# A change to a kernel

A Trainium2 kernel in Tile for eight cores. Each change is traced through the code before it is run; then its result is given, and at the end why.

## The inputs

From the reference program:

~~~python
D_MODEL = 2048
BATCH = 1
SEQ = 1024
DEPTH = 1
D_MIX = D_MODEL
RWKV_W = D_MIX // 2
HGRN_W = D_MIX - RWKV_W
RWKV_HEAD = 64
RWKV_HEADS = RWKV_W // RWKV_HEAD
HGRN_EXPAND = 128
HGRN_HEADS = HGRN_W // HGRN_EXPAND
HGRN_DV = HGRN_W // HGRN_HEADS
DECAY_LORA = 96
A_LORA = 96
CHUNK = 64
NORM_EPS = 1e-6
LNX_EPS = 64e-5
N_RWKV_COLS = 4 * RWKV_W + DECAY_LORA + A_LORA
N_HGRN_COLS = 4 * HGRN_W
N_IN = N_RWKV_COLS + N_HGRN_COLS
kernel_name = "hymba_rwkv7_hgrn2_layer"
_first_inputs = setup_float32
_narrow_inputs = setup_float32
_drawn_inputs = setup_float32
def setup_float32(seed: int = 0) -> dict:
    key = jax.random.key(0)
    ks = jax.random.split(key, 20)
    f32 = jnp.float32
    nrm = lambda k, s, sc: (jax.random.normal(k, s, f32) * sc)
    return {
        "x": nrm(ks[0], (BATCH, SEQ, D_MODEL), 1.0),
        "norm_g": 1.0 + nrm(ks[1], (DEPTH, D_MODEL), 0.02),
        "w_in": nrm(ks[2], (DEPTH, D_MODEL, N_IN), D_MODEL ** -0.5),
        "mu": jax.random.uniform(ks[3], (DEPTH, N_RWKV_COLS), f32, 0.0, 1.0),
        "w0": jax.random.uniform(ks[4], (DEPTH, RWKV_W), f32, -4.0, 0.0),
        "w2": nrm(ks[5], (DEPTH, DECAY_LORA, RWKV_W), 0.1),
        "a0": nrm(ks[6], (DEPTH, RWKV_W), 0.1),
        "a2": nrm(ks[7], (DEPTH, A_LORA, RWKV_W), 0.1),
        "k_k": 0.85 + nrm(ks[8], (DEPTH, RWKV_W), 0.02),
        "k_a": 1.0 + nrm(ks[9], (DEPTH, RWKV_W), 0.02),
        "r_k": nrm(ks[10], (DEPTH, RWKV_HEADS, RWKV_HEAD), 0.1),
        "lnx_w": 1.0 + nrm(ks[11], (DEPTH, RWKV_W), 0.02),
        "lnx_b": nrm(ks[12], (DEPTH, RWKV_W), 0.01),
        "hgrn_norm_g": 1.0 + nrm(ks[13], (DEPTH, HGRN_W), 0.02),
        "lb_param": nrm(ks[14], (DEPTH + 1, HGRN_W), 0.1),
        "w_out": nrm(ks[15], (DEPTH, D_MIX, D_MODEL), D_MIX ** -0.5),
        "final_g": 1.0 + nrm(ks[16], (D_MODEL,), 0.02),
    }
def setup_float32(seed=0):
    import zlib
    import numpy as np
    out = dict(_first_inputs(seed))
    spreads = {}
    factors = {'a0': 4.554,
     'k_k': 8.0,
     'k_a': 8.0,
     'lnx_w': 8.0,
     'lnx_b': 8.0,
     'hgrn_norm_g': 7.459,
     'final_g': 2.899}
    for name, (base, spread) in spreads.items():
        noise = np.random.default_rng([zlib.crc32(name.encode()), seed]).standard_normal(out[name].shape)
        drawn = base * np.exp(spread * noise) if base else spread * noise
        out[name] = __import__('jax').numpy.asarray(drawn.astype(out[name].dtype))
    for name, factor in factors.items():
        out[name] = (out[name] * factor).astype(out[name].dtype)
    return out
def setup_float32(seed=0):
    out = dict(_narrow_inputs(seed))
    wider = {'k_k': 11.39,
     'k_a': 3.76,
     'lnx_w': 5.09,
     'lnx_b': 10.34,
     'hgrn_norm_g': 4.25,
     'final_g': 3.26}
    for name, times in wider.items():
        mean = out[name].mean()
        out[name] = (mean + times * (out[name] - mean)).astype(out[name].dtype)
    return out
def setup_float32(seed=0):
    import zlib
    import numpy as np
    out = dict(_drawn_inputs(seed))
    spreads = {}
    factors = {}
    for name, (base, spread) in spreads.items():
        noise = np.random.default_rng([zlib.crc32(name.encode()), seed]).standard_normal(out[name].shape)
        drawn = base * np.exp(spread * noise) if base else spread * noise
        out[name] = __import__('jax').numpy.asarray(drawn.astype(out[name].dtype))
    for name, factor in factors.items():
        out[name] = (out[name] * factor).astype(out[name].dtype)
    return out
def setup_inputs():
    return {k: jnp.asarray(v).astype(jnp.bfloat16) for k, v in setup_float32(0).items()}
~~~

## The kernel

This version passes the check below. Parts that the changes do not touch are left out, as marked.

~~~python
from contextlib import ExitStack
from concourse import mybir
import concourse.bass as bass
from concourse.libnrt import (
    PhysicalAddress,
    get_dma_mask_from_physical,
    logical_to_physical_core_id,
)
from concourse.kernels.custom_comms.mesh import (
    tile_mesh_allgather_device,
    tile_mesh_alltoall_device,
)
F32 = mybir.dt.float32
BF = mybir.dt.bfloat16
AF = mybir.ActivationFunctionType
OP = mybir.AluOpType
RG = [list(range(8))]
ALL = ("core_a", "core_b", "hbm")
RK_COLS = 4096 + 192
NORM_EPS = 1e-6
LNX_EPS = 64e-5
C_W = 0.6065306597126334
def input_shard_spec():
    return {
        "w0": (None, ALL),
        "w2": (None, None, ALL),
        "a0": (None, ALL),
        "a2": (None, None, ALL),
        "k_k": (None, ALL),
        "k_a": (None, ALL),
        "r_k": (None, ALL, None),
        "lnx_w": (None, ALL),
        "lnx_b": (None, ALL),
        "hgrn_norm_g": (None, ALL),
        "lb_param": (None, ALL),
        "w_out": (None, None, ALL),
        "final_g": (ALL,),
    }
def kernel(tc, ins, outs):
    nc = tc.nc
    V, A, G, T, S = nc.vector, nc.scalar, nc.gpsimd, nc.tensor, nc.sync
    pid = nc.partition_id()
    x, w_in, out = ins["x"], ins["w_in"], outs[0]
    NS = mybir.DependencyInfo(mybir.DependencyClass.NoSync, mybir.DependencyReason.SCHED_ONLY)
    SY = mybir.DependencyInfo(mybir.DependencyClass.Sync, mybir.DependencyReason.DATA)
    with ExitStack() as es:
        cp = es.enter_context(tc.sbuf_pool(name="const", bufs=1))
        pp = es.enter_context(tc.psum_pool(name="psum", bufs=1))
        def C(shape, dt, name):
            return cp.tile(shape, dt, name=name)
        def H(shape, dt, name, bufs=1, tag=None):
            return hp.tile(shape, dt, name=name, tag=tag or name, bufs=bufs)
        def P(shape, dt, name, tag):
            return pp.tile(shape, dt, name=name, tag=tag, bufs=2)
        yr0 = C([128, 8192], BF, "yr0")
        wo = C([128, 16, 256], BF, "wo")
        xres = C([128, 8, 256], BF, "xres")
        fg = C([128, 256], BF, "fg")
        def flat(t):
            return t[:].rearrange("p a b -> p (a b)")
        xs = yr0[:, 0:2048]
        for g in range(2):
            S.dma_start(out=xs[32 * g : 32 * g + 32, :], in_=x[0, bass.ds(pid * 32 + 256 * g, 32), :])
        A.dma_start(out=xs[64:128, :], in_=x[0, bass.ds(pid * 64 + 512, 64), :])
        A.preload_act_table_set("exp_and_others")
        xe = C([48, 128], BF, "xe")
        for e, row in enumerate(((pid * 32 + 1023) % 1024, pid * 32 + 255, pid * 64 + 511)):
            G.dma_start(out=xe[16 * e : 16 * e + 16, :], in_=x[0, bass.ds(row, 1), :].rearrange("o (k p) -> (o k) p", p=128))
        ngr = C([18, 128], BF, "ngr")
        V.memset(ngr[:], 0.0)
        A.dma_start(out=ngr[0:16, :], in_=ins["norm_g"][0, :].rearrange("(k p) -> k p", p=128))
        A.dma_start(out=ngr[16:18, 0:96], in_=ins["mu"][0, 4096:4288].rearrange("(j c) -> j c", c=96))
        ws = [C([128, 16, 128], BF, f"ws{j}") for j in range(8)]
        w_v = w_in[0].rearrange("(k p) c -> p k c", p=128)
        def load_w(j):
            base = j * 1024 if j < 4 else RK_COLS + (j - 4) * 1024
            return S.dma_start(out=ws[j][:], in_=w_v[:, :, bass.ds(pid * 128 + base, 128)])
        wl = flat(wo).rearrange("p (k c) -> p k c", k=16)
        S.dma_start(out=wl, in_=w_in[0, :, 4096:4352].rearrange("(k p) c -> p k c", p=128))
        load_w(1)
        prow = C([32, 128], BF, "prow")
        V.memset(prow[:], 0.0)
        mu = ins["mu"][0, :]
        A.dma_start(out=prow[0:4, :], in_=mu[0:4096].rearrange("(j c) -> j c", c=1024)[:, bass.ds(pid * 128, 128)])
        ploads = [(prow[i : i + 1, :], ins[n][:, :]) for i, n in ((6, "w0"), (7, "a0"), (8, "k_k"), (9, "k_a"), (11, "lnx_w"), (12, "lnx_b"), (13, "hgrn_norm_g"))]
        ploads.append((prow[10:11, :], ins["r_k"].rearrange("a b c -> a (b c)")))
        ploads.append((prow[14:16, :], ins["lb_param"][:, :]))
        w2s = C([96, 128], BF, "w2s")
        a2s = C([96, 128], BF, "a2s")
        ploads += [(w2s[:], ins["w2"][0]), (a2s[:], ins["a2"][0])]
        def sel(ap, pattern, base, cm, op=OP.is_ge, fill=0.0):
            return G.affine_select(ap, ap, pattern, op, fill, base=base, channel_multiplier=cm)
        def grp(ap, g, lo, hi):
            ng = 128 // g
            n = ap.shape[1] // ng
            sel(ap, [[-g, ng], [0, n]], -lo, 1)
            return sel(ap, [[g, ng], [0, n]], hi - 1, -1)
        ident = C([128, 128], BF, "ident")
        G.memset(ident[:], 0.0)
        sel(ident[:], [[-1, 128]], 0, 1, OP.not_equal, 1.0)
        identb = ident[:].unsqueeze(1)
        for d_, s_ in ploads[0:6]:
            G.dma_start(out=d_, in_=s_)
        on128 = C([128, 128], BF, "on128")
        V.memset(on128[:], 1.0 / 128)
        later = C([128, 8], F32, "later")
        V.memset(later[:], 1.0)
        V.memset(later[:, 0:1], 0.0)
        nhalf = C([128, 1], F32, "nhalf")
        V.memset(nhalf[:], -0.5)
        cb = C([128, 4], F32, "cb")
        for i_, v_ in enumerate((5.545177444479562, LNX_EPS, NORM_EPS, 40.0)):
            V.memset(cb[:, i_ : i_ + 1], v_)
        sq = yr0[:, 2048:4096]
        ssq = C([128, 3], F32, "ssq")
        sq_i = A.activation(sq[:, 0:1024], xs[:, 0:1024], AF.Square, accum_out=ssq[:, 0:1])
        for d_, s_ in ploads[6:]:
            S.dma_start(out=d_, in_=s_)
        V.scalar_tensor_tensor(sq[:, 1024:2048], xs[:, 1024:2048], 1.0, xs[:, 1024:2048], OP.mult, OP.mult, accum_out=ssq[:, 2:3])
        V.tensor_tensor(ssq[:, 1:2], ssq[:, 0:1], ssq[:, 2:3], OP.add)
        V.tensor_scalar(ssq[:, 1:2], ssq[:, 1:2], 1.0 / 2048, NORM_EPS, OP.mult, OP.add)
        rs0 = C([128, 1], F32, "rs0")
        G.tensor_tensor(rs0[:], ssq[:, 1:2], nhalf[:, 0:1], OP.pow)
        par = C([128, 34], F32, "par")
        ppg = P([128, 18], BF, "ppg", "rg")
        T.transpose(ppg[:], ngr[:], ident[0:18, 0:18])
        V.tensor_copy(par[:, 16:34], ppg[:])
        V.tensor_scalar(sq, xs, rs0[:, 0:1], None, OP.mult)
        pxe = P([128, 48], BF, "pxe", "proj")
        T.transpose(pxe[:], xe[:], ident[0:48, 0:48])
        xet = C([128, 3, 16], BF, "xet")
        V.tensor_copy(xet[:], pxe[:].rearrange("p (e k) -> p e k", e=3))
        sqe = C([128, 48], BF, "sqe")
        V.tensor_tensor(sqe[:], xet[:].rearrange("p e k -> p (e k)"), xet[:].rearrange("p e k -> p (e k)"), OP.mult)
        pse = P([128, 48], F32, "pse", "proj")
        T.matmul(pse[:], lhsT=on128[:], rhs=sqe[:], start=True, stop=True)
        rse = C([128, 3], F32, "rse")
        V.reduce_sum(rse[:], pse[:].rearrange("p (e k) -> p e k", e=3), axis=mybir.AxisListType.X)
        V.tensor_scalar(rse[:], rse[:], 1.0 / 16, NORM_EPS, OP.mult, OP.add)
        G.tensor_tensor(rse[:], rse[:], nhalf[:].to_broadcast([128, 3]), OP.pow)
        V.tensor_tensor(rse[:, 0:1], rse[:, 0:1], later[:, bass.ds(pid, 1)], OP.mult)
        V.tensor_tensor(xet[:], xet[:], rse[:].unsqueeze(2).to_broadcast([128, 3, 16]), OP.mult)
        hne = C([128, 3, 16], BF, "hne")
        V.tensor_tensor(hne[:], xet[:], par[:, 16:32].unsqueeze(1).to_broadcast([128, 3, 16]), OP.mult)
        hn = flat(xres)
        hn0 = hn[:, 0:1024].rearrange("p (g k j) -> p g k j", g=2, k=16)
        hn1 = hn[:, 1024:2048].rearrange("p (k j) -> p k j", k=16)
        pts = []
        for kq in range(4):
            pt = P([128, 4, 128], BF, "pt", "inv" if kq % 2 else "hg")
            pts.append(pt)
            for k in range(4):
                T.transpose(pt[:, k, :], sq[:, 128 * (4 * kq + k) : 128 * (4 * kq + k) + 128], ident[:])
            ng = par[:, 16 + 4 * kq : 20 + 4 * kq]
            if kq == 1:
                for k in range(4):
                    A.activation(
                        hn0[:, :, 4 + k, :], pt[:, k, 0:64].rearrange("p (g j) -> p g j", g=2), AF.Copy, scale=ng[:, k : k + 1],
                    )
                continue
            hn_i = V.tensor_tensor(
                hn0[:, :, 4 * kq : 4 * kq + 4, :].rearrange("p g k j -> p k g j"),
                pt[:, :, 0:64].rearrange("p k (g j) -> p k g j", g=2),
                ng.unsqueeze(2).unsqueeze(3).to_broadcast([128, 4, 2, 32]), OP.mult,
            )
        for kq in range(4):
            i_ = V.tensor_tensor(
                hn1[:, 4 * kq : 4 * kq + 4, :], pts[kq][:, :, 64:128],
                par[:, 16 + 4 * kq : 20 + 4 * kq].unsqueeze(2).to_broadcast([128, 4, 64]), OP.mult,
            )
            tc.add_manual_dep(i_.ins, hn_i.ins.name, NS, reason="the first half goes first")
            hn1_i = i_
        hna_t = [cp.tile([128, 8256], BF, name=f"hna{h}") for h in range(2)]
        hna0 = hna_t[0][:, 0:8192].rearrange("p (g r k j) -> p g r k j", g=2, r=8, k=16)
        hna1 = hna_t[1][:, 0:8192].rearrange("p (r k j) -> p r k j", r=8, k=16)
        def gather(dst, src, stream):
            tile_mesh_allgather_device(tc, dst, src, "R P F -> S P R F", replica_groups=RG, stream=stream)
        for g in range(2):
            gather(hna0[:, g].rearrange("p r k j -> p r (k j)"), hn0[:, g].rearrange("p k j -> p (k j)"), g)
        ld = load_w(0)
        tc.add_manual_dep(ld.ins, hn1_i.ins.name, SY, reason="the gathers go first")
        lor = C([96, 2, 131], BF, "lor")
        V.memset(lor[:], 0.0)
        for ty in range(2):
            pl = P([128, 131], F32, "pl", "rg")
            for o, r in (
                (pl[0:96, 0:66].rearrange("p (g j) -> p g j", g=2)[:, :, 1:33], lambda k: hn0[:, :, k, :]),
                (pl[0:96, 67:131], lambda k: hn1[:, k, :]),
                (pl[0:96, 0:99].rearrange("p (e j) -> p e j", e=3)[:, :, 0], lambda k: hne[:, :, k]),
            ):
                for k in range(16):
                    T.matmul(o, lhsT=wl[:, k, 96 * ty : 96 * ty + 96], rhs=r(k), start=k == 0, stop=k == 15)
            lraw = C([96, 131], BF, f"lraw{ty}")
            A.activation(lraw[:], pl[0:96, :], AF.Copy)
            d = lor[:, ty, 1:131]
            V.tensor_tensor(d, lraw[:, 0:130], lraw[:, 1:131], OP.subtract)
            lor_i = V.scalar_tensor_tensor(d, d, par[0:96, 32 + ty : 33 + ty], lraw[:, 1:131], OP.mult, OP.add)
            if ty == 0:
                A.activation(d, d, AF.Tanh)
        lora = yr0[0:96, 4096:6192].rearrange("p (r a t) -> p r a t", r=8, a=2)
        gather(lora.rearrange("p r a t -> p r (a t)"), lor[:].rearrange("p a t -> p (a t)"), 2)
        def full(name, v, dt=BF):
            t = C([128, 128], dt, name)
            i_ = G.memset(t[:], v)
            tc.add_manual_dep(i_.ins, lor_i.ins.name, SY, reason="the gathers go first")
            return t
        bd1 = full("bd1", 1.0)
        sel(bd1[:], [[-64, 2], [0, 64]], 0, 1)
        sel(bd1[:], [[64, 2], [0, 64]], 63, -1)
        m_lt = full("m_lt", 1.0)
        sel(m_lt[:], [[1, 128]], -1, -1)
        m_tt1 = full("m_tt1", 0.0)
        G.memset(m_tt1[:].rearrange("p (g j) -> p g j", j=2)[:, :, 1], 1.0)
        grp(m_tt1[:], 2, 0, 1)
        sel(m_tt1[:], [[-1, 128]], 0, 1, OP.not_equal, 1.0)
        LEVELS = (2, 4, 8, 16, 32, 64)
        m_p, p1b = {}, {}
        for m in LEVELS:
            m_p[m] = C([128, 64], BF, f"m_p{m}")
            i_ = G.memset(m_p[m][:], 1.0)
            tc.add_manual_dep(i_.ins, lor_i.ins.name, SY, reason="the gathers go first")
            grp(m_p[m][:], 2 * m, m, 2 * m)
            sel(m_p[m][:], [[-2 * m, 64 // m], [-1, m]], 0, 1, OP.not_equal, 1.0)
            p1b[m] = C([128, 8, 128], BF, f"p1_{m}")
            i_ = V.tensor_copy(p1b[m][:], identb.to_broadcast([128, 8, 128]))
            tc.add_manual_dep(i_.ins, hn_i.ins.name, NS, reason="the norm goes first")
        bd64 = C([128, 128], BF, "bd64")
        V.tensor_scalar(bd64[:], bd1[:], 1.0 / 64, None, OP.mult)
        cen = C([128, 128], BF, "cen")
        V.tensor_tensor(cen[:], ident[:], bd64[:], OP.subtract)
        zer = C([128, 128], BF, "zer")
        V.memset(zer[:], 0.0)
# ... lines 233 to 242 left out
        for j in (2, 5, 6, 4, 3, 7):
            ld = load_w(j)
            tc.add_manual_dep(ld.ins, lor_i.ins.name, SY, reason="the gathers go first")
        hn1_go = G.tensor_copy(hn1[0:1, 0, 0:1], hn1[0:1, 0, 0:1])
        tc.add_manual_dep(hn1_go.ins, ld.ins.name, SY, reason="the sections go first")
        gather(hna1.rearrange("p r k j -> p r (k j)"), hn1.rearrange("p k j -> p (k j)"), 3)
        scr = C([1, 1], BF, "scr")
        hn1_in = G.tensor_copy(scr[:], hna_t[1][0:1, 0:1])
        m_h = {}
        for m in (8, 4):
            m_h[m] = C([128, 128], BF, f"m_h{m}")
            ms = G.memset(m_h[m][:], 0.0)
            if m == 8:
                tc.add_manual_dep(ms.ins, lor_i.ins.name, SY, reason="the gathers go first")
            else:
                tc.add_manual_dep(ms.ins, mask_i.ins.name, NS, reason="in order")
            G.memset(m_h[m][:].rearrange("p (g j) -> p g j", j=2 * m)[:, :, m : 2 * m], 1.0)
            mask_i = grp(m_h[m][:], 2 * m, 0, m)
        m_d4 = C([128, 128], BF, "m_d4")
        ms = G.memset(m_d4[:], 1.0)
        tc.add_manual_dep(ms.ins, mask_i.ins.name, NS, reason="in order")
        grp(m_d4[:], 4, 0, 4)
        sel(m_d4[:], [[1, 128]], 0, -1)
        ppar = P([128, 32], BF, "ppar", "rg")
        ppar_i = T.transpose(ppar[:], prow[:], ident[0:32, 0:32])
        V.tensor_copy(par[:, 0:16], ppar[:, 0:16])
        der = C([128, 16], F32, "der")
        V.tensor_scalar(der[:, 0:4], par[:, 0:4], -1.0, 1.0, OP.mult, OP.add)
        V.tensor_scalar(der[:, 4:6], par[:, 6:8], 0.5, None, OP.mult)
        V.tensor_scalar(der[:, 6:7], par[:, 9:10], 0.5, None, OP.mult)
        V.tensor_scalar(der[:, 7:8], par[:, 9:10], -0.5, 1.0, OP.mult, OP.add)
        V.tensor_tensor(der[:, 11:12], par[:, 14:15], par[:, 15:16], OP.subtract)
        phase_a = []
        phase_a.append(A.activation(der[:, 12:13], der[:, 11:12], AF.Tanh, scale=0.5))
        V.tensor_scalar(der[:, 13:14], der[:, 12:13], -0.5, 0.5, OP.mult, OP.add)
        V.tensor_scalar(der[:, 14:15], der[:, 12:13], 0.5, 0.5 + 2.4e-7, OP.mult, OP.add)
        def pc(i):
            return par[:, i : i + 1]
        def dc(i):
            return der[:, i : i + 1]
        lw_h = [C([128, 4, 129], F32, f"lw{h}") for h in range(2)]
        ta_h = [C([128, 512], BF, f"ta{h}") for h in range(2)]
        lw_aff = []
        for h in range(2):
            pw = P([128, 512], F32, "pw", "hg")
            pa = P([128, 512], F32, "pa", "hg")
            for ps, w_, ty in ((pw, w2s, 0), (pa, a2s, 1)):
                for g in range(2 - h):
                    lo, n_ = (67, 64) if h else (1 + 33 * g, 32)
                    T.matmul(ps[:, 256 * g : 256 * g + 8 * n_], lhsT=w_[:], rhs=lora[:, :, ty, lo : lo + n_], start=True, stop=True)
            V.memset(lw_h[h][:, :, 0:1], 0.0)
            lwv = lw_h[h][:, :, 1:129]
            phase_a.append(A.activation(lwv, pw[:].rearrange("p (b t) -> p b t", b=4), AF.Tanh, scale=0.5, bias=dc(4)))
            lw_aff.append(V.tensor_scalar(lwv, lwv, 0.5, 0.5, OP.mult, OP.add))
            phase_a.append(A.activation(ta_h[h][:], pa[:], AF.Tanh, scale=0.5, bias=dc(5)))
        pre6 = A.preload_act_table_set("natural_log_exp_and_others")
        for a_ in phase_a:
            tc.add_manual_dep(pre6.ins, a_.ins.name, NS, reason="act table order")
        exps = []
        def act(*a, **k):
            i_ = A.activation(*a, **k)
            if a[2] in (AF.Exp, AF.Ln):
                exps.append(i_)
                tc.add_manual_dep(i_.ins, pre6.ins.name, NS, reason="act table order")
            return i_
        hp = es.enter_context(tc.sbuf_pool(name="half", bufs=1, reuse_waits="tile"))
        late = [
            (wo[:], ins["w_out"][0].rearrange("(k p) c -> p k c", p=128)),
            (xres[:], x[0].rearrange("(n t) d -> t n d", t=128)[:, :, bass.ds(pid * 256, 256)]),
            (fg[:], ins["final_g"][:].unsqueeze(0).to_broadcast([128, 256])),
        ]
        for d_, s_ in late:
            ld = S.dma_start(out=d_, in_=s_)
            tc.add_manual_dep(ld.ins, hn1_in.ins.name, SY, reason="the gathers go first")
# ... lines 317 to 323 left out
        def v4(ap):
            return ap.rearrange("p (b t) -> p b t", b=4)
        def proj(h, j):
            ps = P([128, 512], F32, "proj", "proj")
            if h == 0 and j == 1:
                for g in range(2):
                    for k in range(16):
                        mm_i = T.matmul(
                            ps[:, 256 * g : 256 * g + 256], lhsT=ws[j][:, k, :], rhs=hna0[:, g, :, k, :], start=k == 0, stop=k == 15
                        )
                    if g == 0:
                        tc.add_manual_dep(ppar_i.ins, mm_i.ins.name, NS, reason="the projection goes first")
                return ps
            for k in range(16):
                rhs = hna1[:, :, k, :] if h else hna0[:, :, :, k, :].rearrange("p g r j -> p (g r) j")
                T.matmul(ps[:], lhsT=ws[j][:, k, :], rhs=rhs, start=k == 0, stop=k == 15)
            return ps
        def mixed(h, j):
            ps = proj(h, j)
            mp = H([128, 513], BF, "mp", 2)
            first = h == 0
            if h == 0:
                V.memset(mp[:, 0:1], 0.0)
            else:
                V.tensor_copy(mp[:, 0:1], carry[:, j : j + 1])
            cp_i = act(mp[:, 1:513], ps[:], AF.Copy, scale=pc(j))
            if first and j != 1:
                tc.add_manual_dep(cp_i.ins, phase_a[-1].ins.name, NS, reason="lora first")
            if h == 0:
                cy_i = V.tensor_copy(carry[:, j : j + 1], mp[:, 512:513])
            o = H([128, 512], BF, f"mx{j}")
            st_i = V.scalar_tensor_tensor(o[:], ps[:], dc(j), mp[:, 0:512], OP.mult, OP.add)
            return o
        def sigm(o, z):
            e_ = H([128, 512], F32, "sg", 2)
            zc = H([128, 512], BF, "tmp", 2)
            V.tensor_scalar(zc[:], z[:], -40.0, None, OP.max)
            act(e_[:], zc[:], AF.Exp, scale=-1.0)
            act(e_[:], e_[:], AF.Ln, bias=1.0)
            act(o[:], e_[:], AF.Exp, scale=-1.0)
        def tokmajor(src, dst, tag):
            pt = P([128, 4, 128], BF, "ptk", tag)
            for b in range(4):
                T.transpose(pt[:, b, :], src[:, 128 * b : 128 * b + 128], ident[:])
            act(dst, pt[:], AF.Copy)
        def rwkv(h):
            R = {}
            lw, ta = lw_h[h], ta_h[h]
            gc = H([128, 4, 129], F32, "gc")
            V.tensor_tensor_scan(
                gc[:].rearrange("p b t -> p (b t)"), scm1[:].rearrange("p b t -> p (b t)"),
                lw[:].rearrange("p b t -> p (b t)"), 0.0, OP.mult, OP.add,
            )
            wr = H([128, 3, 4], F32, "wr", 2)
            act(wr[:, 0, :], gc[:, :, 64], AF.Exp, scale=-C_W)
            gd = lw
            V.tensor_tensor(gd[:], gc[:], gc[:, :, 64:65].to_broadcast([128, 4, 129]), OP.subtract)
            act(wr[:, 1, :], gd[:, :, 128], AF.Exp, scale=-C_W)
            V.tensor_tensor(wr[:, 2, 0:3], wr[:, 1, 0:3], wr[:, 0, 1:4], OP.mult)
# ... lines 383 to 390 left out
            kkr = H([128, 512], BF, "kkr")
            V.tensor_scalar(kkr[:], kx[:], pc(8), None, OP.mult)
            ksq = H([128, 512], BF, "tmp", 2)
            V.tensor_tensor(ksq[:], kkr[:], kkr[:], OP.mult)
            pn = P([128, 512], F32, "pn", "rg")
            T.matmul(pn[:], lhsT=bd1[:], rhs=ksq[:], start=True, stop=True)
            nn = H([128, 512], F32, "fr")
# ... lines 398 to 406 left out
            aneg = H([128, 512], BF, "tmp", 2)
            V.tensor_scalar(aneg[:], ta[:], -0.5, -0.5, OP.mult, OP.add)
            V.tensor_tensor(bet[:], kkn[:], aneg[:], OP.mult)
            V.tensor_tensor(bet[:], bet[:], e_n[:], OP.mult)
            k2 = H([128, 512], BF, "k2")
            V.tensor_scalar(k2[:], ta[:], dc(6), dc(7), OP.mult, OP.add)
            V.tensor_tensor(k2[:], k2[:], kx[:], OP.mult)
            kh = H([128, 512], BF, "kh")
# ... lines 415 to 418 left out
            rk = H([128, 512], BF, "rk")
            V.tensor_scalar(rk[:], rx[:], pc(10), None, OP.mult)
            V.tensor_tensor(rk[:], rk[:], k2[:], OP.mult)
            def amat(l, r, hd, dst, pool):
                ps = P([128, 4, 128], F32, "pam", "rg")
                for b in range(4):
                    T.matmul(
# ... lines 426 to 430 left out
                if pool:
                    act(dst, ps[:], AF.Copy)
                    G.affine_select(dst, dst, [[0, 4], [1, 128]], OP.is_ge, 0.0, base=0, channel_multiplier=-1)
                else:
                    V.tensor_tensor(dst, ps[:], m_lt[:].unsqueeze(1).to_broadcast([128, 4, 128]), OP.mult)
            lt = H([128, 8, 128], BF, "lt")
            tm = H([128, 8, 128], BF, "tm")
# ... lines 438 to 441 left out
            def hs(t, hd):
                return t[:, 4 * hd : 4 * hd + 4, :]
            for hd in range(2):
                amat(bet, alp, hd, hs(lt, hd), False)
            V.tensor_tensor(lt[:], lt[:], identb.to_broadcast([128, 8, 128]), OP.add)
            V.tensor_tensor(tt[:], lt[:], m_tt1[:].unsqueeze(1).to_broadcast([128, 8, 128]), OP.mult)
            ptm = P([128, 8, 128], BF, "ptm", "inv")
            for i in range(8):
                T.transpose(ptm[:, i, :], tt[:, i, :], ident[:])
            act(tm[:], ptm[:], AF.Copy)
            for m in LEVELS:
                def hc(ap, q):
                    if len(ap.shape) == 3:
                        return ap.rearrange("p i (g q m) -> p i g q m", q=2, m=m)[:, :, :, q, :]
                    return ap.rearrange("p (g q m) -> p g q m", q=2, m=m)[:, :, q, :]
                def pgm(ap):
                    return ap.rearrange("p i (g m) -> p i g m", m=m)
                p1 = p1b[m]
                pq = P([128, 8, 64], F32, "pq", "inv")
                for i in range(8):
                    T.matmul(pq[:, i, :], lhsT=lt[:, i, :], rhs=hc(tm[:, i, :], 0), start=True, stop=True)
                V.tensor_tensor(
                    hc(p1[:], 0), pgm(pq[:]),
                    m_p[m][:].rearrange("p (g m) -> p g m", m=m).unsqueeze(1).to_broadcast([128, 8, 64 // m, m]), OP.mult,
                )
                if m < 64:
                    pt2 = P([128, 8, 64], F32, "pt2", "inv")
                    for i in range(8):
                        T.matmul(pt2[:, i, :], lhsT=tt[:, i, :], rhs=hc(p1[:, i, :], 0), start=True, stop=True)
                pqt = P([128, 8, 64], F32, "pqt", "inv")
                for i in range(8):
                    T.matmul(pqt[:, i, :], lhsT=p1[:, i, :], rhs=hc(tt[:, i, :], 1), start=True, stop=True)
                if m < 64:
                    act(hc(tm[:], 0), pgm(pt2[:]), AF.Copy)
                act(hc(tt[:], 1), pgm(pqt[:]), AF.Copy)
            vx = mixed(h, 2)
            xa = H([128, 4, 2, 128], BF, "xa")
            tokmajor(alp, xa[:, :, 1, :], "rg")
            bt_t = H([128, 4, 128], BF, "bt_t")
            tokmajor(bet, bt_t[:], "rg")
            kh_t = H([128, 4, 128], BF, "kh_t")
            tokmajor(kh, kh_t[:], "rg")
            vx_t = H([128, 4, 128], BF, "vx_t")
            tokmajor(vx, vx_t[:], "rg")
            for hd in range(2):
                amat(kh, alp, hd, hs(ak, hd), False)
                amat(bet, rh, hd, hs(rb, hd), True)
                amat(kh, rh, hd, hs(rkm, hd), True)
            pbn = P([128, 512], F32, "pbn", "rg")
            T.matmul(pbn[:], lhsT=bd1[:], rhs=rk[:], start=True, stop=True)
            bon = H([128, 512], BF, "bon", 1, "kkr")
            V.tensor_tensor(bon[:], pbn[:], vx[:], OP.mult)
            px = P([128, 4, 128], F32, "px", "rg")
            for b in range(4):
                for hd in range(2):
                    sl = slice(64 * hd, 64 * hd + 64)
                    T.matmul(px[:, b, sl], lhsT=ak[:, 4 * hd + b, :], rhs=vx_t[:, b, sl], start=True, stop=True)
            act(xa[:, :, 0, :], px[:], AF.Copy)
            ua = H([128, 4, 2, 128], BF, "ua", 1, "tm")
            for bb in range(2):
                pu = P([128, 2, 2, 128], F32, "pu", "inv")
                for b2 in range(2):
                    for hd in range(2):
                        b, sl = 2 * bb + b2, slice(64 * hd, 64 * hd + 64)
                        T.matmul(pu[:, b2, :, sl], lhsT=tt[:, 4 * hd + b, :], rhs=xa[:, b, :, sl], start=True, stop=True)
                act(ua[:, 2 * bb : 2 * bb + 2], pu[:], AF.Copy)
            pm = P([128, 4, 128], F32, "pm", "inv")
            pnn = P([128, 4, 128], F32, "pnn", "inv")
            for b in range(4):
                T.matmul(pm[:, b, :], lhsT=ua[:, b, 1, :], rhs=bt_t[:, b, :], start=True, stop=True)
# ... lines 512 to 514 left out
            for hd in range(2):
                sl = slice(64 * hd, 64 * hd + 64)
                V.tensor_tensor(mbd[sl, :, sl], pm[sl, :, sl], ident[sl, sl].unsqueeze(1).to_broadcast([64, 4, 64]), OP.add)
                V.tensor_tensor(nbd[sl, :, sl], pnn[sl, :, sl], wr[sl, 2, :].unsqueeze(2).to_broadcast([64, 4, 64]), OP.mult)
            pr = P([128, 4, 128], F32, "pr", "rg")
            for b in range(4):
                for hd in range(2):
                    sl = slice(64 * hd, 64 * hd + 64)
                    T.matmul(pr[sl, b, :], lhsT=ua[:, b, 1, sl], rhs=rb[:, 4 * hd + b, :], start=True, stop=True)
            rt = H([128, 4, 128], BF, "rt", 1, "e_c")
            V.tensor_tensor(rt[:], pr[:], v4(rh[:]), OP.add)
            py = P([128, 4, 128], F32, "py", "rg")
            for b in range(4):
                for hd in range(2):
                    sl = slice(64 * hd, 64 * hd + 64)
                    T.matmul(py[sl, b, :], lhsT=ua[:, b, 0, sl], rhs=rb[:, 4 * hd + b, :], start=b == 0, stop=False, skip_group_check=True)
                    T.matmul(py[sl, b, :], lhsT=vx_t[:, b, sl], rhs=rkm[:, 4 * hd + b, :], start=False, stop=False, skip_group_check=True)
            st = state["r"]
            if h == 1:
                st0_ = H([128, 128], BF, "st", 6)
                V.tensor_scalar(st0_[:], st[:], wr[:, 0, 0:1], None, OP.mult)
                st = st0_
            for b in range(4):
                if not (h == 1 and b == 3):
                    pst = P([128, 128], F32, "pst", "inv")
                    T.matmul(pst[:], lhsT=mbd[:, b, :], rhs=st[:], start=True, stop=True)
                    stn = H([128, 128], BF, "st", 6)
                    V.scalar_tensor_tensor(stn[:], pst[:], wr[:, 2, b : b + 1], nbd[:, b, :], OP.mult, OP.add)
                T.matmul(py[:, b, :], lhsT=st[:], rhs=rt[:, b, :], start=False, stop=b == 3, skip_group_check=True)
                st = stn
            state["r"] = st
            yb = H([128, 512], BF, "yb", 2, "tmp")
            act(yb[:], py[:].rearrange("p b t -> p (b t)"), AF.Copy)
            pc_ = P([128, 512], F32, "pc_", "rg")
            T.matmul(pc_[:], lhsT=cen[:], rhs=yb[:], start=True, stop=True)
            ysq = H([128, 512], BF, "tmp", 2)
            act(ysq[:], pc_[:], AF.Square)
            pv = P([128, 512], F32, "pv", "rg")
            T.matmul(pv[:], lhsT=bd64[:], rhs=ysq[:], start=True, stop=True)
            rv = H([128, 512], F32, "fr")
# ... lines 555 to 557 left out
            V.tensor_tensor(yn[:], pc_[:], rv[:], OP.mult)
            V.tensor_scalar(yn[:], yn[:], pc(11), pc(12), OP.mult, OP.add)
            V.tensor_tensor(yn[:], yn[:], bon[:], OP.add)
            R["yn"] = yn
            return R
        def gate_r(h):
            gx = mixed(h, 3)
            gs = H([128, 512], BF, "gs", 1, "e_n")
            sigm(gs, gx)
            return gx, gs
        def gate_h(h):
            pg = proj(h, 7)
            hg = H([128, 512], BF, "hgt", 1, "hq")
            act(hg[:], pg[:], AF.Copy)
            gh = H([128, 512], BF, "gh", 1, "e_p")
            sigm(gh, hg)
            return hg, gh
        def fill(am, mask, ps):
            V.copy_predicated(am[:], mask[:].bitcast(mybir.dt.uint16).unsqueeze(1).to_broadcast([128, 4, 128]), ps[:])
# ... lines 577 to 622 left out
                def sp(t, q):
                    return t[:].rearrange("p (g q m) -> p g q m", q=2, m=m)[:, :, q, :]
# ... lines 625 to 683 left out
        for ty in range(2):
            yrt[0, ty, 0] = yr0[:, 4096 * ty : 4096 * ty + 4096].rearrange("p (r t) -> p r t", r=8)
        for (ty, u), j in (((0, 0), 1), ((0, 1), 0), ((1, 0), 2), ((1, 1), 5)):
            yrt[1, ty, u] = flat(ws[j]).rearrange("p (r t) -> p r t", r=8)
        def exchange(h, ty, y, g):
            V.tensor_tensor(y[:], y[:], g[0][:], OP.mult)
            V.tensor_tensor(ysb[h][ty][:], y[:], g[1][:], OP.mult)
            if h == 0:
                gather(yrt[0, ty, 0], ysb[h][ty][:], ty)
            else:
                for u in range(2):
                    gather(yrt[1, ty, u], ysb[h][ty][:, 256 * u : 256 * u + 256], 4 + 2 * ty + u)
        oas = {}
        last = {}
        def after(eng, i_):
            if eng in last:
                tc.add_manual_dep(i_.ins, last[eng].ins.name, NS, reason="order of the output stage")
            last[eng] = i_
        def part(n, ps, ty, opens=True):
            for k in range(8 * ty, 8 * ty + 8):
                if n < 4:
                    l_ = yrt[0, ty, 0][:, k % 8, 128 * n : 128 * n + 128]
                else:
                    l_ = yrt[1, ty, (n - 4) // 2][:, k % 8, 128 * (n % 2) : 128 * (n % 2) + 128]
                i_ = T.matmul(ps, lhsT=l_, rhs=wo[:, k, :], start=opens and k == 0, stop=k == 15, skip_group_check=True)
        opp = {}
        def first_type(n):
            opp[n] = P([128, 256], F32, "oproj", "proj" if n < 6 else "inv")
            part(n, opp[n], 0)
# ... lines 713 to 748 left out
        def stats(n):
            sr = srs[n] = H([128, 2], F32, "sr", 4)
            after("v", V.reduce_sum(sr[:, 0:1], oas[n][:, :, 256:258].bitcast(F32).rearrange("p r o -> p (r o)"), axis=mybir.AxisListType.X))
            after("a", act(sr[:, 1:2], sr[:, 0:1], AF.Ln, scale=1.0 / 2048, bias=cb[:, 2:3]))
            after("a", act(sr[:, 1:2], sr[:, 1:2], AF.Exp, scale=-0.5))
        def write(n):
            ov = oas[n][:, :, 0:256]
            after("v", V.tensor_scalar(ov, ov, srs[n][:, 1:2], None, OP.mult))
            return S.dma_start(out=out[0, 128 * n : 128 * n + 128, :].rearrange("t (r c) -> t r c", r=8), in_=ov)
# ... lines 758 to 796 left out
        for n in range(4, 8):
            outproj(n)
            if n in (4, 7):
                tc.add_manual_dep(late.pop(0).ins, last["a"].ins.name, SY, reason="the pieces go first")
# ... lines 801 to 805 left out
~~~

## The check

Each version is built for the chip and then run in the instruction-level simulator with its race detector on. The run must end, and the outputs must be finite and agree with the reference within bounds. A version can fail by a data race, a semaphore race, a deadlock, NaN or inf, wrong values, a read of memory that it has not written, or a refusal by the build. The simulator fills memory that was never written with NaN and refuses most reads of bytes that still belong to an earlier tile. Tile gives a tile its slot at its first write; tiles of one tag take their slots in the order in which the code first writes them, while other ready work may be reordered; a deadlock over slots is found when the kernel is built.

## Change 1, to the kernel above

~~~diff
--- before.py
+++ after.py
@@ -59,25 +59,25 @@
         def flat(t):
             return t[:].rearrange("p a b -> p (a b)")
         xs = yr0[:, 0:2048]
-        for g in range(2):
-            S.dma_start(out=xs[32 * g : 32 * g + 32, :], in_=x[0, bass.ds(pid * 32 + 256 * g, 32), :])
-        A.dma_start(out=xs[64:128, :], in_=x[0, bass.ds(pid * 64 + 512, 64), :])
-        A.preload_act_table_set("exp_and_others")
-        xe = C([48, 128], BF, "xe")
-        for e, row in enumerate(((pid * 32 + 1023) % 1024, pid * 32 + 255, pid * 64 + 511)):
-            G.dma_start(out=xe[16 * e : 16 * e + 16, :], in_=x[0, bass.ds(row, 1), :].rearrange("o (k p) -> (o k) p", p=128))
-        ngr = C([18, 128], BF, "ngr")
-        V.memset(ngr[:], 0.0)
-        A.dma_start(out=ngr[0:16, :], in_=ins["norm_g"][0, :].rearrange("(k p) -> k p", p=128))
-        A.dma_start(out=ngr[16:18, 0:96], in_=ins["mu"][0, 4096:4288].rearrange("(j c) -> j c", c=96))
+        for c in range(2):
+            cs = slice(1024 * c, 1024 * c + 1024)
+            for g in range(2):
+                S.dma_start(out=xs[32 * g : 32 * g + 32, cs], in_=x[0, bass.ds(pid * 32 + 256 * g, 32), cs])
+            A.dma_start(out=xs[64:128, cs], in_=x[0, bass.ds(pid * 64 + 512, 64), cs])
+        ngr = C([16, 128], BF, "ngr")
+        A.dma_start(out=ngr[:], in_=ins["norm_g"][0, :].rearrange("(k p) -> k p", p=128))
+        mlr = C([2, 128], BF, "mlr")
+        V.memset(mlr[:], 0.0)
+        A.dma_start(out=mlr[:, 0:96], in_=ins["mu"][0, 4096:4288].rearrange("(j c) -> j c", c=96))
         ws = [C([128, 16, 128], BF, f"ws{j}") for j in range(8)]
         w_v = w_in[0].rearrange("(k p) c -> p k c", p=128)
-        def load_w(j):
+        def load_w(j, eng=S):
             base = j * 1024 if j < 4 else RK_COLS + (j - 4) * 1024
-            return S.dma_start(out=ws[j][:], in_=w_v[:, :, bass.ds(pid * 128 + base, 128)])
+            return eng.dma_start(out=ws[j][:], in_=w_v[:, :, bass.ds(pid * 128 + base, 128)])
         wl = flat(wo).rearrange("p (k c) -> p k c", k=16)
-        S.dma_start(out=wl, in_=w_in[0, :, 4096:4352].rearrange("(k p) c -> p k c", p=128))
-        load_w(1)
+        A.dma_start(out=wl, in_=w_in[0, :, 4096:4352].rearrange("(k p) c -> p k c", p=128))
+        load_w(1, A)
+        A.preload_act_table_set("exp_and_others")
         prow = C([32, 128], BF, "prow")
         V.memset(prow[:], 0.0)
         mu = ins["mu"][0, :]
@@ -103,54 +103,41 @@
             G.dma_start(out=d_, in_=s_)
         on128 = C([128, 128], BF, "on128")
         V.memset(on128[:], 1.0 / 128)
-        later = C([128, 8], F32, "later")
-        V.memset(later[:], 1.0)
-        V.memset(later[:, 0:1], 0.0)
         nhalf = C([128, 1], F32, "nhalf")
         V.memset(nhalf[:], -0.5)
         cb = C([128, 4], F32, "cb")
         for i_, v_ in enumerate((5.545177444479562, LNX_EPS, NORM_EPS, 40.0)):
             V.memset(cb[:, i_ : i_ + 1], v_)
         sq = yr0[:, 2048:4096]
-        ssq = C([128, 3], F32, "ssq")
-        sq_i = A.activation(sq[:, 0:1024], xs[:, 0:1024], AF.Square, accum_out=ssq[:, 0:1])
+        ssq = C([128, 5], F32, "ssq")
+        for c in range(2):
+            lo = 1024 * c
+            A.activation(sq[:, lo : lo + 544], xs[:, lo : lo + 544], AF.Square, accum_out=ssq[:, 2 * c : 2 * c + 1])
+            V.scalar_tensor_tensor(
+                sq[:, lo + 544 : lo + 1024], xs[:, lo + 544 : lo + 1024], 1.0, xs[:, lo + 544 : lo + 1024],
+                OP.mult, OP.mult, accum_out=ssq[:, 2 * c + 1 : 2 * c + 2],
+            )
         for d_, s_ in ploads[6:]:
             S.dma_start(out=d_, in_=s_)
-        V.scalar_tensor_tensor(sq[:, 1024:2048], xs[:, 1024:2048], 1.0, xs[:, 1024:2048], OP.mult, OP.mult, accum_out=ssq[:, 2:3])
-        V.tensor_tensor(ssq[:, 1:2], ssq[:, 0:1], ssq[:, 2:3], OP.add)
-        V.tensor_scalar(ssq[:, 1:2], ssq[:, 1:2], 1.0 / 2048, NORM_EPS, OP.mult, OP.add)
+        V.reduce_sum(ssq[:, 4:5], ssq[:, 0:4], axis=mybir.AxisListType.X)
+        V.tensor_scalar(ssq[:, 4:5], ssq[:, 4:5], 1.0 / 2048, NORM_EPS, OP.mult, OP.add)
         rs0 = C([128, 1], F32, "rs0")
-        G.tensor_tensor(rs0[:], ssq[:, 1:2], nhalf[:, 0:1], OP.pow)
+        G.tensor_tensor(rs0[:], ssq[:, 4:5], nhalf[:, 0:1], OP.pow)
         par = C([128, 34], F32, "par")
-        ppg = P([128, 18], BF, "ppg", "rg")
-        T.transpose(ppg[:], ngr[:], ident[0:18, 0:18])
-        V.tensor_copy(par[:, 16:34], ppg[:])
-        V.tensor_scalar(sq, xs, rs0[:, 0:1], None, OP.mult)
-        pxe = P([128, 48], BF, "pxe", "proj")
-        T.transpose(pxe[:], xe[:], ident[0:48, 0:48])
-        xet = C([128, 3, 16], BF, "xet")
-        V.tensor_copy(xet[:], pxe[:].rearrange("p (e k) -> p e k", e=3))
-        sqe = C([128, 48], BF, "sqe")
-        V.tensor_tensor(sqe[:], xet[:].rearrange("p e k -> p (e k)"), xet[:].rearrange("p e k -> p (e k)"), OP.mult)
-        pse = P([128, 48], F32, "pse", "proj")
-        T.matmul(pse[:], lhsT=on128[:], rhs=sqe[:], start=True, stop=True)
-        rse = C([128, 3], F32, "rse")
-        V.reduce_sum(rse[:], pse[:].rearrange("p (e k) -> p e k", e=3), axis=mybir.AxisListType.X)
-        V.tensor_scalar(rse[:], rse[:], 1.0 / 16, NORM_EPS, OP.mult, OP.add)
-        G.tensor_tensor(rse[:], rse[:], nhalf[:].to_broadcast([128, 3]), OP.pow)
-        V.tensor_tensor(rse[:, 0:1], rse[:, 0:1], later[:, bass.ds(pid, 1)], OP.mult)
-        V.tensor_tensor(xet[:], xet[:], rse[:].unsqueeze(2).to_broadcast([128, 3, 16]), OP.mult)
-        hne = C([128, 3, 16], BF, "hne")
-        V.tensor_tensor(hne[:], xet[:], par[:, 16:32].unsqueeze(1).to_broadcast([128, 3, 16]), OP.mult)
+        ppg = P([128, 16], BF, "ppg", "rg")
+        T.transpose(ppg[:], ngr[:], ident[0:16, 0:16])
+        V.tensor_copy(par[:, 16:32], ppg[:])
+        drs = C([128, 128], BF, "drs")
+        V.tensor_scalar(drs[:], ident[:], rs0[:, 0:1], None, OP.mult)
         hn = flat(xres)
         hn0 = hn[:, 0:1024].rearrange("p (g k j) -> p g k j", g=2, k=16)
         hn1 = hn[:, 1024:2048].rearrange("p (k j) -> p k j", k=16)
         pts = []
         for kq in range(4):
-            pt = P([128, 4, 128], BF, "pt", "inv" if kq % 2 else "hg")
+            pt = P([128, 4, 128], F32, "pt", "inv" if kq % 2 else "hg")
             pts.append(pt)
             for k in range(4):
-                T.transpose(pt[:, k, :], sq[:, 128 * (4 * kq + k) : 128 * (4 * kq + k) + 128], ident[:])
+                T.matmul(pt[:, k, :], lhsT=xs[:, 128 * (4 * kq + k) : 128 * (4 * kq + k) + 128], rhs=drs[:], start=True, stop=True)
             ng = par[:, 16 + 4 * kq : 20 + 4 * kq]
             if kq == 1:
                 for k in range(4):
@@ -179,24 +166,35 @@
             gather(hna0[:, g].rearrange("p r k j -> p r (k j)"), hn0[:, g].rearrange("p k j -> p (k j)"), g)
         ld = load_w(0)
         tc.add_manual_dep(ld.ins, hn1_i.ins.name, SY, reason="the gathers go first")
+        pml = P([128, 2], BF, "pml", "proj")
+        T.transpose(pml[:], mlr[:], ident[0:2, 0:2])
+        V.tensor_copy(par[:, 32:34], pml[:])
         lor = C([96, 2, 131], BF, "lor")
-        V.memset(lor[:], 0.0)
+        lraw = C([96, 2, 131], BF, "lraw")
+        lmx = C([96, 2, 131], BF, "lmx")
+        V.memset(lraw[:], 0.0)
         for ty in range(2):
-            pl = P([128, 131], F32, "pl", "rg")
+            pl = P([128, 128], F32, "pl", "rg")
             for o, r in (
-                (pl[0:96, 0:66].rearrange("p (g j) -> p g j", g=2)[:, :, 1:33], lambda k: hn0[:, :, k, :]),
-                (pl[0:96, 67:131], lambda k: hn1[:, k, :]),
-                (pl[0:96, 0:99].rearrange("p (e j) -> p e j", e=3)[:, :, 0], lambda k: hne[:, :, k]),
+                (pl[0:96, 0:64].rearrange("p (g j) -> p g j", g=2), lambda k: hn0[:, :, k, :]),
+                (pl[0:96, 64:128], lambda k: hn1[:, k, :]),
             ):
                 for k in range(16):
                     T.matmul(o, lhsT=wl[:, k, 96 * ty : 96 * ty + 96], rhs=r(k), start=k == 0, stop=k == 15)
-            lraw = C([96, 131], BF, f"lraw{ty}")
-            A.activation(lraw[:], pl[0:96, :], AF.Copy)
-            d = lor[:, ty, 1:131]
-            V.tensor_tensor(d, lraw[:, 0:130], lraw[:, 1:131], OP.subtract)
-            lor_i = V.scalar_tensor_tensor(d, d, par[0:96, 32 + ty : 33 + ty], lraw[:, 1:131], OP.mult, OP.add)
+            mul = par[0:96, 32 + ty : 33 + ty]
+            w = lraw[:, ty, :]
+            A.activation(w[:, 0:66].rearrange("p (g j) -> p g j", g=2)[:, :, 1:33], pl[0:96, 0:64].rearrange("p (g j) -> p g j", g=2), AF.Copy)
+            V.tensor_copy(w[:, 67:131], pl[0:96, 64:128])
+            V.tensor_scalar(lor[:, ty, 0:34:33], w[:, 32:66:33], mul, None, OP.mult)
+            V.tensor_scalar(lor[:, ty, 66:67], w[:, 130:131], mul, None, OP.mult)
+            d = lmx[:, ty, :] if ty == 0 else lor[:, ty, :]
+            for lo, hi in ((1, 33), (34, 66), (67, 131)) if ty else ((1, 131),):
+                V.tensor_tensor(d[:, lo:hi], w[:, lo - 1 : hi - 1], w[:, lo:hi], OP.subtract)
+                lor_i = V.scalar_tensor_tensor(d[:, lo:hi], d[:, lo:hi], mul, w[:, lo:hi], OP.mult, OP.add)
             if ty == 0:
-                A.activation(d, d, AF.Tanh)
+                V.tensor_copy(lor[:, 0, 1:68:33], d[:, 1:68:33])
+                A.activation(lor[:, 0, 2:68].rearrange("p (g j) -> p g j", g=2)[:, :, 0:31], d[:, 2:68].rearrange("p (g j) -> p g j", g=2)[:, :, 0:31], AF.Tanh)
+                A.activation(lor[:, 0, 68:131], d[:, 68:131], AF.Tanh)
         lora = yr0[0:96, 4096:6192].rearrange("p (r a t) -> p r a t", r=8, a=2)
         gather(lora.rearrange("p r a t -> p r (a t)"), lor[:].rearrange("p a t -> p (a t)"), 2)
         def full(name, v, dt=BF):
@@ -280,6 +278,13 @@
             return par[:, i : i + 1]
         def dc(i):
             return der[:, i : i + 1]
+        def firsts(r0, r1, a0, a1, e0, e1):
+            return lora[:, r0:r1, a0:a1, 1 + 33 * e0 : 2 + 33 * (e1 - 1) : 33]
+        def lasts(r0, r1, e0, e1):
+            return lora[:, r0:r1, :, 33 * e0 : 1 + 33 * (e1 - 1) : 33]
+        V.tensor_tensor(firsts(1, 8, 0, 2, 0, 3), firsts(1, 8, 0, 2, 0, 3), lasts(0, 7, 0, 3), OP.add)
+        V.tensor_tensor(firsts(0, 1, 0, 2, 1, 3), firsts(0, 1, 0, 2, 1, 3), lasts(7, 8, 0, 2), OP.add)
+        A.activation(firsts(0, 8, 0, 1, 0, 3), firsts(0, 8, 0, 1, 0, 3), AF.Tanh)
         lw_h = [C([128, 4, 129], F32, f"lw{h}") for h in range(2)]
         ta_h = [C([128, 512], BF, f"ta{h}") for h in range(2)]
         lw_aff = []
~~~

### Trace

1. The diff, hunk by hunk.
- Input: `xs` loads are split into two column halves. `xe` goes. `ngr` shrinks to [16,128], and `mlr` [2,128] is new. `wl` and `ws[1]` load on the ACT queue, and the table preload moves after them.
- Norm: `later` goes. `ssq` has 5 columns, four of them filled by two ACT and two Vector accumulations.
- Edges and scaling: `pxe`, `pse`, `rse`, `xet` and `hne` go. `drs` is ident times rs0. `pt` becomes F32 and is filled by matmuls instead of transposes.
- Lora: `pml` (tag "proj") fills par 32:34. `lraw` and `lmx` are [96,2,131]. `pl` has 128 columns and two groups. Edge columns 0, 33, 66 of `lor` now carry something else, and tanh is split.
- After the gather: `firsts`/`lasts` add in place on `lora`, followed by a tanh.

2. Input loads. For c=0, cs is 0:1024; for c=1, 1024:2048. Rows 0:32, 32:64 and 64:128 are written for each c, so all 128 by 2048 of `xs` is written, with the same token rows as before. `load_w(j, eng=S)` takes its default from `S`, bound at the top. The later `load_w(0)` and `load_w(j)` still use S, and j=1 goes on A. The Trainium skill's DMA page names Sync and Scalar as the HWDGE issuers for plain loads, so the move to A is legal.

3. Sum of squares. c=0: ACT covers 0:544 into column 0, Vector 544:1024 into column 1. c=1: ACT covers 1024:1568 into column 2, Vector 1568:2048 into column 3. `V.reduce_sum(ssq[:, 4:5], ssq[:, 0:4]...)` sums four written F32 columns, and column 4 then feeds the pow on G. Is any column missed or counted twice? 544+480+544+480 is 2048, each column once. The squares land in `sq` as scratch that no printed line reads afterwards.

4. Scaling by matmul. `T.matmul(pt[:, k, :], lhsT=xs[...], rhs=drs[:], start=True, stop=True)` gives xs_slice transposed times diag(rs0), that is feature by token with each token column scaled. That is the former result of scaling and then transposing. Rounding: rs0 becomes bf16 in `drs`, but the scaled `sq` was rounded to bf16 before; the product now stays in fp32 until `hn`. A relative error of about 2^-9 per token is comparable with other bf16 roundings here.
   Bank size: 4·128·4 is 2048 bytes, exactly one bank. Four `pt` tiles use two "hg" and two "inv" slots; with bufs=2 none waits for another. Does each start=True harm its neighbours? It clears the bits of the bank, not the data, and no matmul accumulates there, so columns already written survive.

5. Parameters. `ngr` is wholly written by one DMA. `ppg` [128,16] comes from a [16,128] transpose with `ident[0:16, 0:16]`, then par 16:32. `mlr` is memset whole, columns 0:96 are loaded, and `pml` [128,2] fills par 32:34. Both transpose counts are even, which suits the 2-byte pair writes that the Trainium skill's PSUM page describes. par[0:96, 32+ty] is therefore written before `mul` reads it. `pml` takes a "proj" slot and is released by one Vector copy; nothing it needs depends on later projections.

6. `pl`. Columns 0:64 receive hn0[:, :, k, :] as [2,32], and 64:128 receive hn1 as 64. Each group runs 16 matmuls, and the first stops before the second starts. Could the second start spoil the first? Only if the first still had to accumulate, and it has stopped. `w` columns 1..32 and 34..65 come from ACT, 67..130 from Vector; 0, 33, 66 keep the memset zero. ACT and Vector read one bank: Tile serializes two engines on one bank of a tensor, so no collision arises.

7. `lor` coverage. Slice 0:34:33 is columns 0 and 33, from w columns 32 and 65; column 66 comes from w 130. Each holds mu times the last raw value of its group.
   ty=0: `lmx` gets 1:131. The copy 1:68:33 writes columns 1, 34, 67 untouched by tanh. `lor[:, 0, 2:68]` viewed as two rows of 33 and cut to 31 gives 2..32 and 35..65; the last tanh gives 68..130. Together with 0, 33, 66 that is all 131 columns.
   ty=1: 1..32, 34..65 and 67..130 are written directly, leaving the edge columns intact. No unwritten byte reaches the gather, although `lor` lost its memset.

8. Is the token shift still right? A group's first column has w prior = 0, so it holds cur·(1−mu). The missing term is mu·prev. `firsts(1,8,0,2,0,3)` is columns 1, 34, 67 of cores 1..7, and `lasts(0,7,0,3)` is columns 0, 33, 66 of cores 0..6: core 1 takes core 0, core 4 takes core 3, core 7 takes core 6. For core 0, columns 34 and 67 take core 7's columns 0 and 33, that is tokens 255 and 511 before tokens 256 and 512. Core 0 column 1 is token 0 and gets nothing, matching the old `later` zero. The tanh then covers columns 1, 34, 67 of a=0 on all eight cores, once each.

9. Order around `lora`. The adds read and write yr0[0:96, 4096:6192] after the gather that writes it, and the pw/pa matmuls read it after the tanh; all are accesses of one tile that Tile tracks. Could a peer's later gather into yr0 4096:8192 hit these accesses? It is a collective on a tracked destination, and the matmuls that read the added columns come later than the adds do, so the new accesses lie inside the interval already guarded.

10. Table order. The new tanh is not in `phase_a`. Could `pre6` overtake it? The h=0 pw matmuls read its columns, and their activation is in `phase_a`, ahead of `pre6` on the same strict-FIFO ACT queue. That chain settles it. Tanh and exp share `exp_and_others` by the Trainium skill's ScalarE page.

11. Operands and hangs. `firsts` has a partition dim and dims 7, 2, 3, the same rank as the passing hn0 product. All starts are partition 0. Vector now waits on gather 2, but `lor` needs only earlier Vector work, so no cycle appears. Space: about 1.0 KiB of new tiles against about 0.6 KiB removed, a small growth.

12. Left-out lines: 233 to 242 could use a removed name such as `sq_i`; this cannot be settled from the print, and no printed line does.

13. Weighing. No certain fault was found. The riskiest new access is the in-place add on strided columns of the gathered `lora`, closed by the column count of step 8 and by `V.tensor_tensor(firsts(0, 1, 0, 2, 1, 3), ..., lasts(7, 8, 0, 2), OP.add)` for core 0. The small remaining doubts are bf16 rounding and space. The forecast is a pass.

Verdict before the run: it passes the check (chance of passing: 85 in 100).

### Result

The version passed the check.

## Why change 1 passed

A near version read memory that it had not written, or went out of bounds:

~~~text
concourse.bass_interp.WorkerFailure: Worker process crashed during simulation: 2 (exit code 1), 3 (exit code 1), 4 (exit code 1), 5 (exit code 1), 7 (exit code 1)
Worker 2 raised RuntimeError: Attempt to read data for sbuf tensor lor_229 (id: 33) accessed memory that's partially uninitialized
(The other workers' errors are in this exception's `raised`, and on stderr.)
~~~

From that version to this one:

~~~diff
--- before.py
+++ after.py
@@ -194,5 +194,5 @@
             if ty == 0:
                 V.tensor_copy(lor[:, 0, 1:68:33], d[:, 1:68:33])
-                A.activation(lor[:, 0, 2:66].rearrange("p (g j) -> p g j", g=2)[:, :, 0:31], d[:, 2:66].rearrange("p (g j) -> p g j", g=2)[:, :, 0:31], AF.Tanh)
+                A.activation(lor[:, 0, 2:68].rearrange("p (g j) -> p g j", g=2)[:, :, 0:31], d[:, 2:68].rearrange("p (g j) -> p g j", g=2)[:, :, 0:31], AF.Tanh)
                 A.activation(lor[:, 0, 68:131], d[:, 68:131], AF.Tanh)
         lora = yr0[0:96, 4096:6192].rearrange("p (r a t) -> p r a t", r=8, a=2)
~~~

The easiest place to break was full coverage of `lor`. The passing kernel cleared it with `V.memset(lor[:], 0.0)`; the change clears `lraw` instead, so every column of `lor` needs its own write before `gather(lora..., lor[:]..., 2)` reads the whole tile.

For `ty == 0` the slices 0:34:33 and 66:67 write columns 0, 33 and 66. The copy 1:68:33 writes 1, 34 and 67. The last tanh writes 68 to 130. The rest depends on `lor[:, 0, 2:68]`: 66 columns in two rows of 33, cut to 31, give 2 to 32 and 35 to 65. All 131 are written.

The near version used 2:66, two rows of 32, so the same cut gave 2 to 32 and 34 to 64. Column 65 had no writer, which fits "accessed memory that's partially uninitialized" on `lor`. The message names the tensor, not the reader; the gather is the likely one. Column 34 was also put through tanh before its previous-token term was added, so its value would have been wrong too (not run).

The deciding rule is the check's: never-written memory may as a rule not be read. The values hold because `firsts`/`lasts` add mu times the previous token after the gather, and for `ty == 0` the tanh of those columns follows.

On a chip. No chip run of this version is shown, and a pass in the simulator leaves that open.

The trace in hindsight. The forecast was right. Step 7 decided it: its column lists, recounted, cover all 131 columns for both `ty`, including 35..65, exactly where the near version failed. Step 8's pairing is also right: core 0's columns 34 and 67 take core 7's columns 0 and 33.

Step 11 is false in "`lor` needs only earlier Vector work": `lor` also needs the `pl` matmuls and ACT's `AF.Copy` and `AF.Tanh`. None of those waits for gather 2, so the absence of a cycle stands.

The pass settles the doubts of steps 12 and 13: no left-out line broke on a removed name such as `sq_i`, the space fitted, and the bf16 `drs` stayed within the bounds.

To carry over. When a change drops the memset of a tile that is later sent whole, list the columns each strided write covers; for a slice that is split and then cut, compute the row length from the slice bounds first.
